# Attention, cross-attention, gated feed-forward, and a three-branch recurrent, convolution and pooling block

A Trainium2 kernel in Tile, and a series of changes to it. Each change is traced through the code, then its result is given.

The kernel streams weight units in the order of the list `units`: `w_load` brings each into a two-buffer raw ring, `w_conv` splits it into hi and lo parts in the four-buffer wh/wl ring or in room listed in `spare`, and `w_take` hands it out. Most large products are three TensorE passes over such hi and lo parts, accumulated in PSUM banks of tags "g", "a", "b" and "c", which ScalarE and VectorE read out. Background work is written as generators that `beside` queues and `tick` resumes from inside `mm3`, so the recurrence of `rwkv_steps` runs between the projections' matmuls. Phase pools such as `xa`, `ff` and `b2` follow one another on the same SBUF space, while tag "B" of pool `big` gives five large buffers across phases. Tile orders conflicting accesses through slot releases and semaphores, except that two TensorE instructions get queue order only.

## The inputs

The reference program's inputs, by name, type and shape:

~~~text
x: float32 [1, 512, 1024]
mem: float32 [1, 256, 1024]
ln_g: float32 [1, 3, 1024]
ln_b: float32 [1, 3, 1024]
mix_wo: float32 [1, 1024, 1024]
sb_win: float32 [1, 1024, 3072]
fox_win: float32 [0, 1024, 3088]
fox_bf: float32 [0, 16]
ml_win: float32 [0, 1024, 3080]
ml_bi: float32 [0, 4]
ml_bf: float32 [0, 4]
gla_win: float32 [0, 1024, 3088]
gla_wa2: float32 [0, 16, 512]
gla_ba: float32 [0, 512]
gla_norm_g: float32 [0, 256]
xa_wq: float32 [1, 1024, 1024]
xa_wkv: float32 [1, 1024, 2048]
xa_wo: float32 [1, 1024, 1024]
ffn_up: float32 [1, 1024, 5632]
ffn_conv: float32 [1, 3, 1, 5632]
ffn_conv_b: float32 [1, 5632]
ffn_down: float32 [1, 2816, 1024]
pre_norm_w_2: float32 [1, 1024]
post_norm_w_2: float32 [1, 1024]
w_in_2: float32 [1, 1024, 8320]
mu_shift_2: float32 [1, 2176]
rwkv_w0_2: float32 [1, 512]
rwkv_w_up_2: float32 [1, 64, 512]
rwkv_a0_2: float32 [1, 512]
rwkv_a_up_2: float32 [1, 64, 512]
rwkv_k_k_2: float32 [1, 512]
rwkv_k_a_2: float32 [1, 512]
rwkv_r_k_2: float32 [1, 8, 64]
rwkv_gn_w_2: float32 [1, 512]
rwkv_gn_b_2: float32 [1, 512]
vres_down_2: float32 [0, 1024, 32]
vres_mu_2: float32 [0, 32]
vres_v0_2: float32 [0, 512]
vres_up_2: float32 [0, 32, 512]
conv_w_2: float32 [1, 3, 512]
pool_w_2: float32 [1, 4, 128, 128]
pool_scale_2: float32 [1, 512]
w_branch_2: float32 [1, 3, 512, 1024]
w_out_2: float32 [1, 1024, 1024]
~~~

## The kernel

This version passes the check below. Parts that the changes do not touch are left out, as marked.

~~~python
import math
import functools
from contextlib import ExitStack
import concourse.bass as bass
import concourse.tile as tile
from concourse import mybir
from concourse._compat import with_exitstack
from concourse.masks import make_identity
F32 = mybir.dt.float32
F32R = mybir.dt.float32r
I32 = mybir.dt.int32
AF = mybir.ActivationFunctionType
ALU = mybir.AluOpType
PSUM = bass.MemoryType.PSUM
P = 128
S = 512
D = 1024
KC = D // P
NT = S // P
M = 256
HD = 64
CH = 64
NCH = S // CH
NPAIR = 8
FF = 2816
NF = FF // P
ALPHA = 2.0 ** 0.25
LN_EPS = 1e-5
RMS_EPS = 1e-6
MAGIC = 0x5F3759DF
COLS = {}
_at = 0
for _n, _w in (("ffw0", 2 * NF), ("ffw1", 2 * NF), ("ffw2", 2 * NF), ("ffb", 2 * NF), ("mu", 17), ("w0", 4), ("a0", 4),
               ("k_k", 4), ("k_a", 4), ("r_k", 4), ("gn_w", 4), ("gn_b", 4), ("cw0", 4), ("cw1", 4), ("cw2", 4),
               ("pool_scale", 4), ("inv", 16)):
    COLS[_n] = _at
    _at += _w
C0 = float(math.exp(-0.5))
GN_EPS = 64e-5
def f32(ap):
    return ap.bitcast(F32)
class Split:
    def __init__(self, hi, lo):
        self.hi, self.lo = hi, lo
WAIT = {
    "quant": 1550, "turn": 4, "sn0": 1, "sn1": 4, "sn2": 5, "sn3": 3, "st0": 5, "st1": 4, "st2": 5, "st3": 4,
    "gate": 4, "p1": 2, "p2": 5, "p3": 4, "p4": 3, "ac": 2, "tk": 2, "inv": 1, "invn": 3, "pw0": 4, "pw1": 4,
    "pw2": 6, "pw3": 7, "mx": 4, "ysp": 1, "gl": 1, "xc": 4, "x1": 1, "x2": 2, "x3": 2, "so": 2, "mp": 2, "pp": 1,
    "ss": 2, "us": 3, "ye": 4, "yo": 3, "yt": 1, "at0": 1, "at1": 1, "at2": 1, "at3": 1, "at4": 1,
    "at5": 2, "mh0": 2, "mh1": 3, "mh2": 1, "mh3": 2, "mh4": 1, "mix": 2, "as7": 2, "qa": 1650, "as": 1,
}
@with_exitstack
def model_kernel(ctx: ExitStack, tc: tile.TileContext, a: dict, out: bass.AP, dbg: dict):
    nc = tc.nc
    stop = dbg.get("stop")
    V, G, A, T = nc.vector, nc.gpsimd, nc.scalar, nc.tensor
    ctx.enter_context(tc.manual_schedule())
    const = ctx.enter_context(tc.tile_pool(name="const", bufs=1))
    wp = ctx.enter_context(tc.tile_pool(name="wp", bufs=1))
    big = ctx.enter_context(tc.tile_pool(name="big", bufs=1))
    sm = ctx.enter_context(tc.tile_pool(name="sm", bufs=1))
    psp = ctx.enter_context(tc.tile_pool(name="psp", bufs=1, space=PSUM))
    ALLS = slice(None)
    tok = lambda t: slice(t * P, (t + 1) * P)
    rows = lambda c: slice(32 * c, 32 * c + 32)
    hrow = lambda e: slice(HD * e, HD * e + HD)
    c3 = lambda x: x.rearrange("p (c t) -> p c t", t=CH)
    def bank(tag, name, shape=None):
        return psp.tile(shape or [P, S], F32, tag=tag, bufs={"g": 3, "a": 2, "b": 2, "c": 1}[tag], name=name)
    def bigt(name, shape, dt=F32R):
        return big.tile(shape, dt, tag="B", bufs=5, name=name)
    def big_split(name, shape):
        return Split(bigt(name + "h", shape), bigt(name + "l", shape))
    def sub(s, *idx):
        return Split(s.hi[idx], s.lo[idx])
    units = []
# ... lines 77 to 79 left out
    RAW, CONV = 2, 4
    raw_of = [lambda: wp.tile([P, 1024], F32, tag="wr", bufs=RAW, name="wr")]
    ahead, lo_ring = [3], [V]
    def w_load():
        i = loaded[0]
        if i >= len(units) or i >= conved[0] + RAW * len(raw_of):
            return False
        raws[i] = raw_of[i % len(raw_of)]()
        u = units[i]
        nc.sync.dma_start(raws[i] if len(u.shape) == 2 else raws[i].rearrange("p (k m) -> p k m", m=M), u)
        loaded[0] += 1
        return True
    def w_conv():
# ... lines 93 to 102 left out
        else:
            w = Split(wp.tile([P, 1024], F32R, tag="wh", bufs=CONV, name="wh"),
                      wp.tile([P, 1024], F32R, tag="wl", bufs=CONV, name="wl"))
# ... lines 106 to 112 left out
        return True
    def w_take():
        i = taken[0]
        taken[0] += 1
        while i not in ready:
            w_load()
            if not w_conv():
                assert i in ready, "no room for the weights"
        return ready.pop(i)
    def w_done(n=1):
        freed[0] += n
    def pump():
        w_load()
        if conved[0] < taken[0] + ahead[0]:
            w_conv()
        w_load()
    def view(w, k, n):
        return Split(w.hi.rearrange("p (k n) -> p k n", k=k, n=n), w.lo.rearrange("p (k n) -> p k n", k=k, n=n))
    back = []
    clock = [0]
    wait = dict(WAIT, **dbg.get("wait", {}))
    quant = [wait["qa"]]
    def tick():
        for b in list(back):
# ... lines 137 to 144 left out
    def drain():
        while back:
            tick()
    def until(done):
        while not done():
            tick()
    def beside(gen, wait=0):
        back.append([gen, wait])
    def together(*gens):
        left = [[g, 0] for g in gens]
# ... lines 155 to 165 left out
    def mm(ps, l, r, start, stop):
        T.matmul(ps, l, r, start=start, stop=stop)
        clock[0] += max(r.shape[-1], 256) / 2.4
        if clock[0] >= quant[0]:
            clock[0] = 0
            return True
        return False
    def mm3(ps, pairs, start=True, stop=True, ticks=True):
        n = len(pairs)
        for z in range(3):
            for j, (l, r) in enumerate(pairs):
                due = mm(ps, (l.hi, l.hi, l.lo)[z], (r.hi, r.lo, r.hi)[z], start=start and z == 0 and j == 0,
                         stop=stop and z == 2 and j == n - 1)
                if due and ticks:
                    tick()
    def split_from(ps, hi, lo):
        A.copy(hi, ps)
        V.tensor_tensor(lo, ps, f32(hi), ALU.subtract)
    def split_to(x, hi, lo, eng=G):
        A.copy(hi, x)
        eng.tensor_tensor(lo, x, f32(hi), ALU.subtract)
        return Split(hi, lo)
    def gemm_T(ps, w, x, t0=0, t1=S):
        wv = view(w, KC, P)
        mm3(ps, [(sub(wv, ALLS, k), sub(x, ALLS, k, slice(t0, t1))) for k in range(KC)])
    def chunk(x, n=S, tag="g"):
        ps = bank(tag, "ps_chunk")
        gemm_T(ps[:, 0:n], w_take(), x, 0, n)
        w_done()
        return ps
    def chunks_by_halves(tags, x):
        pss = [bank(t, "ps_lead") for t in tags]
        ws = [w_take() for _ in tags]
        for ps, w in zip(pss, ws):
            gemm_T(ps[:, 0:256], w, x, 0, 256)
        def rest(ps, w):
            until(lambda: len(turned) == NT)
            gemm_T(ps[:, 256:S], w, x, 256, S)
            w_done()
            return ps
        return [functools.partial(rest, ps, w) for ps, w in zip(pss, ws)]
    def rsqrt(v, eps, fill=()):
        fill = list(fill)
        n = v.shape[1]
        new = lambda name: sm.tile([P, n], F32, tag=f"rs{n}", bufs=12, name=name)
        ve, nv, y, t = new("rs_v"), new("rs_n"), new("rs_y"), new("rs_t")
        V.tensor_scalar(ve, v, eps, None, ALU.add)
        V.tensor_scalar(nv, v, eps, -0.5, ALU.add, ALU.mult)
        V.tensor_scalar(y.bitcast(I32), ve.bitcast(I32), -0.5, float(MAGIC), ALU.mult, ALU.add)
        for _ in range(3):
            if n == 1:
                V.scalar_tensor_tensor(t, y, nv, y, ALU.mult, ALU.mult)
            else:
                V.tensor_tensor(t, y, y, ALU.mult)
                V.tensor_tensor(t, t, nv, ALU.mult)
            if fill:
                fill.pop(0)()
            V.scalar_tensor_tensor(y, t, 1.5, y, ALU.add, ALU.mult)
            if fill:
                fill.pop(0)()
        while fill:
            fill.pop(0)()
        return y
    def col(name, j=0, n=1):
        o = COLS[name] + j
        return colp[:, o:o + n]
    def row_param(make, src, name):
        t = make(name, [P, D])
        nc.sync.dma_start(t, src.partition_broadcast(P))
        return t
    parts = [(0, 14), (14, 22)]
    KEEP_AT = NF - 2
    POOLS = (3, 2, 1, 0)
    def rows_units(name, *steps):
        for n, cs in steps:
            for c in cs:
                if n:
                    spare_units.add(len(units))
                units.append(a[name][n, c])
    MEM_AT = 6
    for hp in range(NPAIR):
        if hp == MEM_AT:
            for u in range(2):
                spare_units.add(len(units))
                units.append(a["memT"][4 * u:4 * u + 4].rearrange("k p m -> p k m"))
        qk = [a["w_qk"][hp], a["w_qk"][NPAIR + hp]]
        v = lambda g: [a["w_v"][g, 0], a["w_v"][g, 1]]
        units += qk + v(0) if hp == 0 else qk + v((hp + 1) // 2) if hp % 2 and hp < 7 else qk
    units += [a["w_xk"][c] for c in range(8)]
    rows_units("w_o", (0, range(4)), (1, range(4)))
    units += [a["w_xv"][n, c] for n in range(2) for c in range(4)]
    units += [a["w_xq"][c] for c in range(8)]
    rows_units("w_xo", (0, range(3)), (1, range(3)), (0, [3]), (1, [3]))
    for f0, f1 in parts:
        for c in range(f0, f1):
            if c == KEEP_AT:
                rows_units("w_dn", (1, range(f0 // 2, f1 // 2)))
            units += [a["w_ff"][j] for j in (c, NF + c)]
        if f1 == NF:
            rows_units("w_dn", (0, range(f0 // 2, f1 // 2)))
        else:
            units += [a["w_dn"][n, c] for n in range(2) for c in range(f0 // 2, f1 // 2)]
    units += [a["w_in"][16]]
    units += [a["w_in"][4 * n + p] for p in (0, 1) for n in range(3)]
    units += [a["w_in"][c + i] for i in range(4) for c in (21, 25, 17, 29)]
    merge_units = lambda n: [u for d in range(0, 8, 2)
                             for u in (a["w_in"][41 + 8 * n + d], a["w_br"][n, d // 2], a["w_in"][42 + 8 * n + d])]
    units += merge_units(1)
    units += [a["w_in"][4 * n + p] for p in (2, 3) for n in range(3)]
    units += [a["w_in"][c + i] for i in POOLS for c in (33, 37)]
    units += merge_units(2)
    units += [a["w_in"][12 + p] for p in range(4)]
    units += [a["w_in"][41 + d] for d in range(KC)] + [a["w_br"][0, d] for d in range(4)]
    rows_units("w_out", (1, range(4)), (0, range(4)))
    xT = big_split("xT", [P, KC, S])
    yT = big_split("yT", [P, NPAIR, S])
    x_raw = {}
    at_ctx = ExitStack()
    at = at_ctx.enter_context(tc.tile_pool(name="at", bufs=1))
    def att(tag, bufs, name, shape=None, dt=F32):
        return at.tile(shape or [P, S], dt, tag=tag, bufs=bufs, name=name)
    def load_x(k):
        x_raw[k] = att("w", 5, "xr")
        nc.sync.dma_start(x_raw[k], a["xT"][k])
    def conv_x(k):
        xr = x_raw.pop(k)
        A.copy(xT.hi[:, k], xr)
        V.tensor_tensor(xT.lo[:, k], xr, f32(xT.hi[:, k]), ALU.subtract)
    om = const.tile([P, 17], F32, name="om")
    oka = const.tile([P, 4], F32, name="oka")
    bd1 = const.tile([P, 2, HD], F32, name="bd1")
    bd1r = const.tile([P, 2, HD], F32R, name="bd1r")
    wup = const.tile([P, 512], F32, name="wup")
    def small_constants():
        V.tensor_scalar(om, col("mu", 0, 17), -1.0, 1.0, ALU.mult, ALU.add)
        V.tensor_scalar(oka, col("k_a", 0, 4), -1.0, 1.0, ALU.mult, ALU.add)
        nc.sync.dma_start(wup[0:64], a["w_up"])
        nc.sync.dma_start(wup[64:128], a["a_up"])
        G.memset(bd1, 0.0)
        for e in range(2):
            G.memset(bd1[hrow(e), e], 1.0)
        G.tensor_copy(bd1r, bd1)
    raw2 = [wp.tile([P, 1024], F32, tag="wr", bufs=RAW, name="wr") for _ in range(2)]
    first = [Split(wp.tile([P, 1024], F32R, tag="wh", bufs=CONV, name="wh"),
                   wp.tile([P, 1024], F32R, tag="wl", bufs=CONV, name="wl")) for _ in range(2)]
    def first_load(c, o):
        nc.sync.dma_start(raw2[c][:, o], units[c][:, o])
    def first_conv(c, o):
        A.copy(first[c].hi[:, o], raw2[c][:, o])
        V.tensor_tensor(first[c].lo[:, o], raw2[c][:, o], f32(first[c].hi[:, o]), ALU.subtract)
    FIRST = [(0, slice(0, 256)), 0, (1, slice(0, 256)), 1, (0, slice(256, 1024)), 2, (1, slice(256, 1024)), 3, 4, 5, 6, 7]
# ... lines 317 to 329 left out
    colp = const.tile([P, a["cols"].shape[1]], F32, name="colp")
    nc.sync.dma_start(colp, a["cols"])
    ident = const.tile([P, P], F32, name="ident")
    make_identity(nc, ident)
    masks = at.tile([P, 3, S], F32, name="masks")
# ... lines 335 to 338 left out
    def qk_tile(name):
        return att("qk", 7, name, dt=F32R)
    k_lo = [at.tile([P, S], F32R, name=f"kl{e}") for e in range(2)]
# ... lines 342 to 380 left out
        def scores(ps, e, i, o):
            n = (i + 1) * P
            for z, part in enumerate((k[e].hi, k[e].lo)):
                T.matmul(ps[:, o:o + n], q[e][:, tok(i)], part[:, 0:n], start=z == 0, stop=z == 1)
# ... lines 385 to 396 left out
        def group(parts):
            ps = bank("b", "ps_t", [P, 4, P])
            s = Split(att("wth", 5, "wth", dt=F32R), att("wtl", 5, "wtl", dt=F32R))
            for n, (e, i, j) in enumerate(parts):
                src, o = w[e, i]
                T.transpose(ps[:, n], src[:, o + j * P:o + (j + 1) * P], ident)
                wT.setdefault((e, j), (s, n))
            split_from(ps.rearrange("p a b -> p (a b)"), s.hi, s.lo)
# ... lines 405 to 451 left out
    for hp in range(NPAIR):
# ... lines 453 to 475 left out
        if hp < NPAIR - 1:
            drain()
        beside(attention(hp, q, k, vs[hp // 2]), wait["as"] if hp < NPAIR - 1 else wait["as7"])
    small_constants()
    quant[0] = wait["quant"]
    kT = bigt("kT", [P, 2, KC, M])
    kT = Split(kT[:, 0], kT[:, 1])
# ... lines 483 to 489 left out
    def dump(tiles):
        for k, t in enumerate(tiles):
            nc.sync.dma_start(out[k], t)
# ... lines 493 to 501 left out
    def half(t, n):
        return hres[:, t, n * 512:(n + 1) * 512]
    def row_stats(t, n):
        if n == 0:
            stats[t] = sm.tile([P, 2, 6], F32, tag="bn", bufs=4, name="bn")
        V.bn_stats(stats[t][:, n], half(t, n))
    def add_residual(ps, t, n, scale=ALPHA):
        if scale is None:
            V.tensor_tensor(half(t, n), half(t, n), ps, ALU.add)
        else:
            V.scalar_tensor_tensor(half(t, n), half(t, n), scale, ps, ALU.mult, ALU.add)
    def moments(t):
        mv = sm.tile([P, 2], F32, tag="mv", bufs=4, name="mv")
        V.bn_aggr(mv, stats[t])
        return mv
    def layer_norm(pool, t, g, b):
        mv = moments(t)
        tmp = pool.tile([P, D], F32, tag="lnt", bufs=1, name="lnt")
        def centred(o):
            o = slice(o, o + 256)
            V.scalar_tensor_tensor(tmp[:, o], hres[:, t, o], mv[:, 0:1], g[:, o], ALU.subtract, ALU.mult)
        rs = rsqrt(mv[:, 1:2], LN_EPS, [functools.partial(centred, o) for o in range(0, D, 256)])
        for n in range(2):
            cs = slice(512 * n, 512 * n + 512)
            V.scalar_tensor_tensor(half(t, n), tmp[:, cs], rs, b[:, cs], ALU.mult, ALU.add)
    def to_T(src, hT, t, c, diag=None):
        ps = bank("b", "ps_hT", [P, 4, P])
        for k in range(4):
# ... lines 530 to 536 left out
    PLAN = [((0, 1), 0, 0, 8), ((0,), 1, 0, 8), ((1,), 1, 0, 8)] + [((t,), n, 0, 8) for t in (2, 3) for n in range(2)]
    PLAN2 = [((0, 1), 0, 0, 8), ((2,), 0, 0, 8)] + [((t,), 1, 0, 8) for t in range(3)] + [((3,), n, 0, 8) for n in range(2)]
    def gemm_rows(x, finish, room, plan=PLAN, kept=()):
        ws = {}
        if room:
            spare.extend(room)
            ahead[0] = 4
        else:
            ws.update(kept)
        pss = {}
        for step in plan:
            if callable(step):
                step()
                continue
            ts, n, k0, k1 = step
            for k in range(k0, k1):
                if (n, k // 2) not in ws:
                    ws[n, k // 2] = view(w_take(), 2, 512)
                for t in ts:
                    if k == 0:
                        pss[t, n] = bank("g", "ps_rows")
                    mm3(pss[t, n], [(sub(x(k), ALLS, tok(t)), sub(ws[n, k // 2], ALLS, k % 2))], start=k == 0, stop=k == 7)
                if k % 2 and n == 0 and ts[-1] == 3:
                    w_done()
            if len(ws) == 8:
                lo_ring[0] = G
            if k1 == 8:
                for t in ts:
                    finish(t, n, pss.pop((t, n)))
        ahead[0], lo_ring[0] = 3, V
    def run_ahead(room):
        spare.extend(room)
        ahead[0] = 8
    def kept_units():
        return {(1, k): view(w_take(), 2, 512) for k in range(4)}
    def spare_in(h, l):
        h, l = (x.rearrange("p a b -> p (a b)").rearrange("p (u n) -> p u n", n=1024) for x in (h, l))
        return [Split(h[:, i], l[:, i]) for i in range(4)]
    turned = set()
    def turn(src, hT, t, diag=None):
        for c in range(2):
            to_T(src, hT(), t, c, diag)
            if c == 0:
                yield
        turned.add(t)
    xa_ctx = ExitStack()
    xa = xa_ctx.enter_context(tc.tile_pool(name="xa", bufs=1))
    def four(name, shape, dt=F32):
        return xa.tile(shape, dt, tag="four", bufs=2, name=name)
    gb1, gb = [], []
    xa_big = lambda name: xa.tile([P, KC, S], F32R, tag="hT", bufs=2, name=name)
    hT = Split(xa_big("h1Th"), xa_big("h1Tl"))
    def finish_norm(pool, gb, hT):
        def finish(t, n, ps):
            add_residual(ps, t, n)
            row_stats(t, n)
            if n == 1:
                layer_norm(pool, t, *gb)
                beside(turn(hres[:, t], hT, t), wait["turn"])
        return finish
    def eight(name, shape):
        return xa.tile(shape, F32R, tag="eight", bufs=2, name=name)
    gemm_rows(lambda k: sub(yT, ALLS, k), finish_norm(xa, gb1, lambda: hT),
              spare_in(eight("wxh", [P, 8, 512]), eight("wxl", [P, 8, 512])),
              PLAN2[:2] + [lambda: gb1.extend(row_param(four, a[n][0], n) for n in ("ln_g", "ln_b"))] + PLAN2[2:])
    vm = eight("vm", [P, 2, 2, D])
    vm = Split(vm[:, 0], vm[:, 1])
    for n in range(2):
        ws = [view(w_take(), 2, 512) for _ in range(4)]
        pss = [bank(t, "ps_v2") for t in ("gg", "gc")[n]]
        for k in range(KC):
            for m in range(2):
                mm3(pss[m], [(sub(memT, ALLS, k, tok(m)), sub(ws[k // 2], ALLS, k % 2))], start=k == 0, stop=k == KC - 1)
            if k % 2:
                w_done()
        for m in range(2):
            d = (ALLS, m, slice(n * 512, (n + 1) * 512))
            split_from(pss[m], vm.hi[d], vm.lo[d])
    if stop == "h1":
        dump([hres[:, t] for t in range(NT)])
        xa_ctx.close()
        return
    qT = big_split("qT", [P, KC, S])
    oT, attended = {}, set()
    def memory_head(h):
        pT = Split(four("pTh", [P, 2, S], F32R), four("pTl", [P, 2, S], F32R))
        prs = []
        for t0 in (0, 2):
            ps = bank("a", "ps_z", [P, 2, M])
            for u in range(2):
                mm3(ps[:, u], [(sub(qT, ALLS, 2 * h + c, tok(t0 + u)), sub(kT, ALLS, 2 * h + c)) for c in range(2)],
                    ticks=False)
            mx, nm, sums, ri = (sm.tile([P, 2], F32, tag=n, bufs=4, name=n) for n in ("mx", "nm", "sums", "ri"))
            V.reduce_max(mx, ps, mybir.AxisListType.X)
            V.tensor_scalar(nm, mx, -1.0 / 16, None, ALU.mult)
            e = xa.tile([P, 2, M], F32, tag="e", bufs=2, name="e")
# ... lines 633 to 656 left out
    def in_turn(gens, n):
        for i in range(n):
            while len(gens) == i:
                yield
            yield from gens[i]
            yield wait["mh4"]
    heads = []
    until(lambda: len(turned) == NT)
    turned.clear()
    for c in range(KC):
        ps = chunk(hT)
        split_from(ps, qT.hi[:, c], qT.lo[:, c])
        if c % 2:
            heads.append(memory_head(c // 2))
            if c == 1:
                beside(in_turn(heads, 4))
    def after_heads():
        drain()
        gb.extend(row_param(four, a[n][1], n) for n in ("ln_g", "ln_b"))
    room = spare_in(xa_big("wxh"), xa_big("wxl"))
    h2 = {}
    def h2T():
        if not h2:
            h2["t"] = big_split("h2T", [P, KC, S])
        return h2["t"]
    def oT_of(k):
        until(lambda: k in attended)
        return oT[k]
    gemm_rows(oT_of, finish_norm(xa, gb, h2T), room,
              [((0, 1), 0, 0, 6), ((0,), 1, 0, 6), after_heads, ((0, 1), 0, 6, 8), ((0,), 1, 6, 8)] + PLAN[2:])
    hT = h2T()
    if stop == "h2":
        dump([hres[:, t] for t in range(NT)])
        xa_ctx.close()
        return
    xa_ctx.close()
    ff_ctx = ExitStack()
    ff = ff_ctx.enter_context(tc.tile_pool(name="ff", bufs=1))
    ff_row = lambda n, s: ff.tile(s, F32, name=n)
    ln_g, ln_b = (row_param(ff_row, a[n][2], n) for n in ("ln_g", "ln_b"))
    pre = row_param(ff_row, a["pre_w"][0], "pre")
    dram = ctx.enter_context(tc.tile_pool(name="dram", bufs=1, space=bass.MemoryType.DRAM))
    x2 = dram.tile([NT, P, D], F32, name="x2")
    h3 = {}
    def h3T():
        if not h3:
            h3["t"] = big_split("h3T", [P, KC, S])
        return h3["t"]
    gv = {}
    gv_big = {}
    def conv(j, ps):
        cw = lambda r: col(f"ffw{r}", j)
        c = ff.tile([P, S], F32, tag="c", bufs=6, name="c")
        A.activation(c, ps, AF.Identity, scale=cw(2), bias=col("ffb", j))
        for r in (1, 0):
            V.scalar_tensor_tensor(c[:, 2 - r:S], ps[:, 0:S - 2 + r], cw(r), c[:, 2 - r:S], ALU.mult, ALU.add)
        return c
    def gated(f, cg, cv):
        end = f == NF - 1
        A.activation(cg, cg, AF.Gelu_apprx_tanh)
        (V if end else G).tensor_tensor(cv, cg, cv, ALU.mult)
        yield wait["gl" if end else "gate"]
        if f < 8:
            if f % 4 == 0:
                gv_big[f // 4] = bigt("gvb", [P, 4, 2, S])
            g = gv_big[f // 4][:, f % 4]
        else:
            g = ff.tile([P, 2, S], F32R, tag="gv", bufs=8, name="gv")
        gv[f] = split_to(cv, g[:, 0], g[:, 1], V if end else G)
    until(lambda: {0, 1} <= turned)
    lead = chunks_by_halves("ggga", hT)
    for pi, (f0, f1) in enumerate(parts):
        if pi:
            run_ahead(spare_in(bigt("wxh", [P, 8, 512]), bigt("wxl", [P, 8, 512])))
        for f in range(f0, f1):
# ... lines 732 to 734 left out
            for isv in range(2):
                ps = lead.pop(0)() if lead else chunk(hT)
                cs.append(conv(f + NF * isv, ps))
            beside(gated(f, *cs))
        last = pi == 1
        def gated_of(f):
            until(lambda: f in gv)
            return gv[f]
        def finish_down(t, n, ps):
            add_residual(ps, t, n, None if last else ALPHA)
            if last:
                row_stats(t, n)
                if n == 1:
                    layer_norm(ff, t, ln_g, ln_b)
                    if stop != "x2":
                        beside(second_in(t, *second_norm(t)), wait[f"sn{t}"])
        def second_norm(t):
            nc.sync.dma_start(x2[t], hres[:, t])
            ms = sm.tile([P, 2], F32, tag="ms2", bufs=4, name="ms")
            hp = ff.tile([P, D], F32, tag="hp", bufs=2, name="hp")
            for n in range(2):
                cs = slice(512 * n, 512 * n + 512)
                sq = ff.tile([P, 512], F32, tag="sq", bufs=2, name="sq")
                A.activation(sq, half(t, n), AF.Square, accum_out=ms[:, n:n + 1])
                G.tensor_tensor(hp[:, cs], half(t, n), pre[:, cs], ALU.mult)
            return ms, hp
        def second_in(t, ms, hp):
            ms2 = sm.tile([P, 1], F32, tag="ms", bufs=4, name="ms2")
# ... lines 763 to 767 left out
            else:
                diag = ff.tile([P, P], F32, tag="diag", bufs=1, name="diag")
                V.tensor_scalar(diag, ident, nx, None, ALU.mult)
            yield wait[f"st{t}"]
            yield from turn(hp, h3T, t, diag)
        if last:
            turned.clear()
            gemm_rows(lambda k: gated_of(f0 + k), finish_down, (), kept=kept)
        else:
            for n in range(2):
                pss = [bank(t, "ps_d") for t in ("aabb" if n == 0 else "gggc")]
                for f in range(f0, f1):
                    if (f - f0) % 2 == 0:
                        w = view(w_take(), 2, 512)
                    for t in range(NT):
                        mm3(pss[t], [(sub(gated_of(f), ALLS, tok(t)), sub(w, ALLS, (f - f0) % 2))], start=f == f0, stop=f == f1 - 1)
                    if (f - f0) % 2:
                        w_done()
                for t in range(NT):
                    finish_down(t, n, pss[t])
    if stop == "x2":
        dump([hres[:, t] for t in range(NT)])
        ff_ctx.close()
        return
    until(lambda: {0, 1} <= turned)
    hT = h3T()
    lead = chunks_by_halves("ggga", hT)
    until(lambda: len(turned) == NT)
    drain()
    ff_ctx.close()
    b2 = ctx.enter_context(tc.tile_pool(name="b2", bufs=1))
    def slot(name, shape=None, dt=F32):
        return b2.tile(shape or [P, S], dt, tag="p", bufs=20, name=name)
    def temp(name, shape=None, dt=F32):
        return b2.tile(shape or [P, S], dt, tag="e", bufs=6, name=name)
    def double(name):
        return b2.tile([P, NT, 4, CH], F32, tag="d", bufs=2, name=name)
    def quad(name, shape, dt=F32):
        return b2.tile(shape, dt, tag="q4", bufs=3, name=name)
    reset = b2.tile([P, NCH, CH], F32, name="reset")
    G.memset(reset, 1.0)
    G.memset(reset[:, :, 0:1], 0.0)
    tri = b2.tile([P, 2, CH], F32, name="tri")
    id64 = b2.tile([P, CH], F32, name="id64")
# ... lines 812 to 818 left out
    def proj_in():
        return lead.pop(0)() if lead else chunk(hT)
    def shifted(j, name, make):
        ps = proj_in()
        s = make(name)
        A.activation(s, ps, AF.Identity, scale=om[:, j:j + 1])
        V.scalar_tensor_tensor(s[:, 1:S], ps[:, 0:S - 1], col("mu", j), s[:, 1:S], ALU.mult, ALU.add)
        return s
    def silu(x, name, ps=False, make=temp):
        sg = make(name + "_s")
        A.activation(sg, x, AF.Sigmoid)
        (V if ps else G).tensor_tensor(sg, x, sg, ALU.mult)
        return sg
    NB2 = 2
    misc = bigt("misc", [P, 16, 2, P], F32)
    ar = misc[:, 0:8].rearrange("p (q z h) e d -> p q z (h e d)", q=2, z=2)
    vu = misc[:, 8:16]
    wa = b2.tile([P, S], F32, name="wa")
    pc = b2.tile([P, NB2, NCH, 1], F32, name="pc")
    rkv, bvs, keep = {}, {}, {}
    ycur, zss, ysplit, normed = {}, {}, set(), set()
    kr = lambda h: slice(CH * h, CH * h + CH)
    ur = lambda h: slice(CH * (1 - h), CH * (1 - h) + CH)
    sts = ar[:, :, 0].rearrange("p q (g d) -> p q g d", d=CH)
    def rwkv_pair(p, ab, abd, a21):
        r, k, v = rkv.pop(p)
        q = p % NB2
        sg, ai = slot("sg"), slot("ai")
        for z, (o, b) in enumerate(((sg, "w0"), (ai, "a0"))):
            ps = bank("b", "ps_wa")
            T.matmul(ps, wup[hrow(z), tok(p)], wa[hrow(z)], start=True, stop=True)
            A.activation(o, ps, AF.Sigmoid, bias=col(b, p))
        sq = slot("sq")
        A.activation(sq, k, AF.Square, scale=col("k_k", p))
        cs = slot("cs")
        V.tensor_tensor_scan(cs, reset.rearrange("p c t -> p (c t)"), sg, 0.0, ALU.mult, ALU.add)
        yield wait["p1"]
        ps = bank("b", "ps_ss")
        for t in range(NT):
            T.matmul(ps[:, 2 * t:2 * t + 2], sq[:, tok(t)], bd1[:, :, 0], start=True, stop=True)
        ss = sm.tile([P, 8], F32, tag="ss", bufs=2, name="ss")
        V.tensor_scalar(ss, ps[:, 0:8], 1e-24, None, ALU.max)
        ri = rsqrt(ss, 0.0)
        rb = slot("rb", [P, 8, HD])
        A.copy(rb, ri.unsqueeze(2).to_broadcast([P, 8, HD]))
        km = slot("km")
        A.activation(km, ai, AF.Identity, scale=col("k_a", p), bias=oka[:, p:p + 1])
        G.tensor_tensor(km, k, km, ALU.mult)
        dec = b2.tile([P, NCH, CH + 1], F32, tag="dec", bufs=1, name="dec")
        G.memset(dec[:, :, 0:1], 1.0)
        A.activation(dec[:, :, 1:CH + 1], c3(cs), AF.Exp, scale=-C0)
        inv = slot("inv")
        A.activation(inv, cs, AF.Exp, scale=C0)
        yield wait["p2"]
        ps = bank("b", "ps_ri")
        for t in range(NT):
            T.transpose(ps[:, tok(t)], rb[:, 2 * t:2 * t + 2].rearrange("p a b -> p (a b)"), ident)
        kk = slot("kk")
        V.scalar_tensor_tensor(kk, k, col("k_k", p), ps, ALU.mult, ALU.mult)
        rk = slot("rk")
        V.scalar_tensor_tensor(rk, r, col("r_k", p), km, ALU.mult, ALU.mult)
        rk = split_to(rk, slot("rkh", dt=F32R), slot("rkl", dt=F32R), V)
        G.tensor_copy(pc[:, q], dec[:, :, CH:CH + 1])
        V.tensor_tensor(c3(ar[:, q, 0]), c3(kk), dec[:, :, 0:CH], ALU.mult)
        G.tensor_tensor(c3(ar[:, q, 1]), c3(r), dec[:, :, 1:CH + 1], ALU.mult)
        yield wait["p3"]
        ps = bank("b", "ps_rk")
        for part in (rk.hi, rk.lo):
            T.matmul(ps, bd1r.rearrange("p a b -> p (a b)"), part, start=part is rk.hi, stop=part is rk.lo)
        bv = slot("bv")
        V.tensor_tensor(bv, ps, v, ALU.mult)
        bvs[p] = bv
        th = lambda x: x.rearrange("p (t h i) -> p t h i", t=NT, h=2)
        bt, kb = slot("bt"), double("kb")
        V.scalar_tensor_tensor(bt, kk, -1.0, ai, ALU.mult, ALU.mult)
        V.tensor_tensor(kb[:, :, 1:3], th(bt), th(inv), ALU.mult)
        G.tensor_tensor(kb[:, :, 0::3], th(km), th(inv), ALU.mult)
        kbh = double("kbh")
        by_chunk = lambda x: x.rearrange("p t (h z) i -> p (t h) (z i)", h=2)
        for o, eng in ((0, V), (4, G)):
            eng.tensor_tensor(by_chunk(kbh)[:, o:o + 4], by_chunk(kb)[:, o:o + 4],
                              pc[:, q, o:o + 4].to_broadcast([P, 4, P]), ALU.mult)
        yield wait["p4"]
        def tokens(src):
            ps = bank("b", "ps_tok", [P, 4, P])
            for t in range(NT):
                T.transpose(ps[:, t], src[:, tok(t)], ident)
            return ps
        ps = tokens(v)
        for h in range(2):
            A.copy(vu[kr(h), h::2, q], ps[kr(h)])
        aa, arr = ([slot(n, [P, NCH, CH]) for _ in range(2)] for n in ("aa", "arr"))
        for o in (0, 4):
            yield wait["tk"]
            pss = [bank("b", "ps_ac", [P, 4, 2, CH]) for _ in range(2)]
            for g in range(o, o + 4):
                for e in range(2):
                    T.matmul(pss[e][:, g - o], by_chunk(kb)[hrow(e), g], ar[hrow(e), q, :, CH * g:CH * g + CH],
                             start=True, stop=True)
            for e in range(2):
                for n, d in ((0, aa), (1, arr)):
                    V.tensor_tensor(d[e][:, o:o + 4], pss[e][:, :, n], tri[:, n:n + 1].to_broadcast([P, 4, CH]), ALU.mult)
        for e in range(2):
            for h in range(2):
                for c in range(2):
                    nc.sync.dma_start(abd[q, e, :, h, c].rearrange("t j i -> j t i"),
# ... lines 925 to 927 left out
        nc.sync.dma_start(ab[q0:q0 + 32], abd[q].rearrange("e t h c j i -> (e t h c) j i"))
        yield wait["ac"]
        at_ = slot("at", [P, NT, P])
        A.copy(at_, tokens(ar[:, q, 0]))
        yield wait["tk"]
        kbt = []
        for h in range(2):
            ps = tokens(kbh.rearrange("p t z i -> p (t z i)")[:, 512 * h:512 * h + 512])
            kbt.append(slot("kbt", [P, 4, P]))
            A.copy(kbt[h], ps)
            yield wait["tk"]
        ps = bank("a", "ps_av", [P, NT, 2, CH])
        for t in range(NT):
            for e in range(2):
                for h in range(2):
# ... lines 943 to 947 left out
    def rwkv_steps(b):
        pairs = (2 * b, 2 * b + 1)
        ab = quad("ab", [64, 32, 32])
        abd = dram.tile([NB2, 2, NT, 2, 2, 32, 32], F32, name=f"abd{b}")
        xtd = dram.tile([NB2, 2, NT, 4, 32, 32], F32, name=f"xtd{b}")
        a21 = slot("a21", [P, NB2, 8, 32])
        def prepared(p):
            while p not in rkv:
                yield
            if p % 2:
                yield wait["pp"]
            yield from rwkv_pair(p, ab, abd, a21)
        yield from together(*[prepared(p) for p in pairs])
# ... lines 961 to 965 left out
        for j in range(31):
            n = 31 - j
            tm = b2.tile([64, 256], F32, tag="tm", bufs=1, name="tm")[:, 0:(j + 1) * n].rearrange("p (c i) -> p c i", i=n)
            V.tensor_tensor(tm, ab[:, j:j + 1, j + 1:32].to_broadcast([64, j + 1, n]),
                            xt[:, 0:j + 1, j:j + 1].to_broadcast([64, j + 1, n]), ALU.mult)
            V.tensor_tensor(xt[:, 0:j + 1, j + 1:32], xt[:, 0:j + 1, j + 1:32], tm, ALU.add)
            if j % wait["invn"] == wait["invn"] - 1:
                yield wait["inv"]
        lo_ring[0] = V
        xc = quad("xc", [P, 16, CH])
        G.memset(xc[:, :, 0:32], 0.0)
        nc.sync.dma_start(xtd.rearrange("q e t c j i -> (q e t c) j i"), xt)
        for c in range(4):
            nc.sync.dma_start(xc[rows(c), :, 32 * (c % 2):32 * (c % 2) + 32],
                              xtd[:, :, :, c].rearrange("q e t j i -> j (q e t) i"))
        yield wait["xc"]
        xn, t1 = slot("xn", [P, 16, 32]), slot("t1", [P, 16, 32])
        V.transpose(xn, xc[:, :, 0:32])
        yield wait["x1"]
        def blocks(l, r, of, to):
            ps = bank("b", "ps_x", [P, 16, 32])
            for n in range(16):
                for h in range(2):
                    T.matmul(ps[rows(2 * h + to), n], l[rows(2 * h + of), n], r[rows(2 * h + of), n], start=True, stop=True)
            return ps
        ps = blocks(a21.rearrange("p q n i -> p (q n) i"), xn, 0, 1)
        A.copy(t1[rows(1)], ps[rows(1)])
        V.tensor_copy(t1[rows(3)], ps[rows(3)])
        yield wait["x2"]
        ps = blocks(t1, xc[:, :, 32:64], 1, 0)
        A.copy(xc[rows(0), :, 32:64], ps[rows(0)])
        V.tensor_copy(xc[rows(2), :, 32:64], ps[rows(2)])
        yield wait["x3"]
        w1, mt = {}, {}
        def chunk_solve(p):
# ... lines 1001 to 1041 left out
        for p in pairs:
            chunk_solve(p)
            yield wait["so"]
        for p in pairs:
            chunk_maps(p)
            chunk_adds(p)
            yield wait["mp"]
        for g in range(1, NCH - 1):
            ps = bank("c", "ps_st", [P, NB2, CH])
# ... lines 1051 to 1069 left out
        mv = sm.tile([P, 2, 2, NT, 2], F32, tag="gmv", bufs=2, name="gmv")
        for e in range(2):
            for q in range(2):
                for t in range(NT):
                    bs = sm.tile([P, 6], F32, tag="gbs", bufs=4, name="gbs")
# ... lines 1075 to 1079 left out
        va = sm.tile([P, 2, 2, NT], F32, tag="gva", bufs=2, name="gva")
# ... lines 1081 to 1095 left out
    def new_y(name):
        ysplit.clear()
        ycur["t"] = bigt(name, [P, 2, 4, S])
    def y_split(i, x):
        yield wait["ysp"]
        split_to(x, ycur["t"][:, 0, i], ycur["t"][:, 1, i])
        ysplit.add(i)
    def rwkv_out(p):
        while p not in zss:
            yield
        o = temp("yo")
        V.scalar_tensor_tensor(o, bvs[p], col("gn_b", p), zss.pop(p), ALU.add, ALU.mult)
        yield wait["yo"]
        ya[p] = split_to(o, slot("yah", dt=F32R), slot("yal", dt=F32R))
    def short_conv(i):
# ... lines 1111 to 1123 left out
        beside(y_split(i, y), 1)
    def pool(i, pw):
        x = temp("pu")
        A.copy(x, proj_in())
        pooled = {}
        beside(pool_window(i, x, pooled))
        zs = silu(proj_in(), "pz", ps=True)
        beside(pool_mix(i, pw, pooled, zs), wait["mix"])
    def pool_window(i, x, pooled):
        win = 2 << i
# ... lines 1134 to 1145 left out
    def pool_mix(i, pw, pooled, zs):
        while not pooled:
            yield
        yield wait["mx"]
        ps = bank("b", "ps_mix")
        mm3(ps, [(sub(pw, ALLS, i), pooled["h"])], ticks=False)
        V.scalar_tensor_tensor(zs, ps, col("pool_scale", i), zs, ALU.mult, ALU.mult)
        yield from y_split(i, zs)
    def gate(g):
        A.activation(g, proj_in(), AF.Sigmoid)
        return g
    def merge(n):
        if "t" not in mT:
            mT["t"] = bigt("merged", [P, KC, S], F32)
        merged = mT["t"]
        y = [sub(Split(ycur["t"][:, 0], ycur["t"][:, 1]), ALLS, i) for i in range(4)] if n else ya
        for d in range(KC):
            g = gate(temp("gate")) if n else gates[:, d]
            if d % 2 == 0:
                w = w_take()
            wv = Split(*[x.rearrange("p (c k n) -> p c k n", c=2, k=4) for x in (w.hi, w.lo)])
            if n:
                until(lambda: len(ysplit) == 4)
            ps = bank("g", "ps_br")
            mm3(ps, [(sub(wv, ALLS, d % 2, k), y[k]) for k in range(4)])
            if d % 2:
                w_done()
            if n == 1:
                V.tensor_tensor(merged[:, d], ps, g, ALU.mult)
            else:
                V.tensor_tensor(g, ps, g, ALU.mult)
                G.tensor_tensor(merged[:, d], merged[:, d], g, ALU.add)
            if n == 0 and d > 1:
                fin(d - 2)
        if n == 0:
            fin(KC - 2)
            fin(KC - 1)
# ... lines 1183 to 1188 left out
    def rwkv_all():
        for b in range(2):
            yield from rwkv_steps(b)
    def rwkv_in(b):
        for p in (2 * b, 2 * b + 1):
            rkv[p] = tuple(shifted(4 * n + p, "rkv"[n], slot) for n in range(3))
    beside(rwkv_all())
    rwkv_in(0)
    new_y("yb")
    for i in range(4):
        short_conv(i)
    merge(1)
    rwkv_in(1)
    pw_raw = temp("pw_raw", [P, 4, P])
# ... lines 1203 to 1205 left out
    new_y("yp")
    for i in POOLS:
        pool(i, pw)
    merge(2)
    for p in range(4):
        z = shifted(12 + p, "z", temp)
        zss[p] = silu(z, "z", make=slot)
        if p < 2:
            until(lambda: p in normed)
            beside(rwkv_out(p), 2)
    gates = bigt("gates", [P, KC, S], F32)
    for d in range(KC):
        gate(gates[:, d])
    drain()
    if stop == "ya":
# ... lines 1221 to 1226 left out
    def fin(d):
        m = mT["t"][:, d]
        mg[d] = Split(mgh[:, d], slot("mgl", dt=F32R))
        A.copy(mg[d].hi, m)
        V.tensor_tensor(mg[d].lo, m, f32(mg[d].hi), ALU.subtract)
# ... lines 1232 to 1238 left out
    def load_xr():
        for t in range(NT):
            xr[t] = [slot("xr") for _ in range(2)]
            for z in range(2):
                nc.sync.dma_start(xr[t][z], x2[t][:, 512 * z:512 * z + 512])
    def finish_out(t, n, ps):
        cs = slice(512 * n, 512 * n + 512)
        if n == 0:
            stats[t] = sm.tile([P, 2, 6], F32, tag="bn", bufs=4, name="bn")
        V.bn_stats(stats[t][:, n], ps)
        if n == 1:
            mv = moments(t)
            ms = sm.tile([P, 1], F32, tag="ms", bufs=4, name="ms")
            V.scalar_tensor_tensor(ms, mv[:, 0:1], mv[:, 0:1], mv[:, 1:2], ALU.mult, ALU.add)
        o = oh[t, n] = temp("oh")
        def scaled(z):
            z = slice(z, z + 512 // (1 + n))
            V.tensor_tensor(o[:, z], ps[:, z], post[:, cs][:, z], ALU.mult)
# ... lines 1257 to 1266 left out
def pack(inputs):
# ... lines 1268 to 1270 left out
    def cols(w):
        k, n = w.shape
        return w.reshape(k // P, P, n // P, P).transpose(2, 1, 0, 3).reshape(n // P, P, k)
    def rows(w, n, kc):
        k, m = w.shape
        return w.reshape(k // (P * kc), kc, P, m // n, n).transpose(3, 0, 2, 1, 4).reshape(m // n, k // (P * kc), P, kc * n)
    def tok(x):
        return x.T.reshape(x.shape[1] // P, P, x.shape[0])
    x, mem = i["x"][0], i["mem"][0]
# ... lines 1280 to 1310 left out
def build(nc, arrays, out_shape, dbg):
    args = {n: nc.dram_tensor(f"in_{n}_dram", v.shape, mybir.dt.from_np(v.dtype), kind="ExternalInput").ap()
            for n, v in arrays.items()}
    out = nc.dram_tensor("out_0_dram", out_shape, F32, kind="ExternalOutput").ap()
    with tile.TileContext(nc) as tc:
        model_kernel(tc, args, out, dbg)
def kernel(**inputs):
    import concourse.bacc as _bacc
    from concourse.bass_utils import run_bass_kernel_spmd as _run
    nc = _bacc.Bacc("TRN2", target_bir_lowering=False, num_devices=1)
    arrays = pack(inputs)
    build(nc, arrays, (1, S, D), {})
    r = _run(nc, [{f"in_{n}_dram": v for n, v in arrays.items()}], core_ids=[0])
    return r.results[0]["out_0_dram"]
~~~

## The check

Each version is built for the chip and then run in the instruction-level simulator with its race detector on. The run must end, and the outputs must be finite and agree with the reference within bounds. A version can fail by a data race (a PSUM bank conflict among them), a semaphore race, a deadlock, NaN or inf, wrong values, a read of memory that it has not written, or a refusal by the build. The simulator fills memory that was never written with NaN and refuses most reads of bytes that still belong to an earlier tile. Tile gives a tile its slot at its first write; tiles of one tag take their slots in the order in which the code first writes them, while other ready work may be reordered; a deadlock over slots is found when the kernel is built.

## Change 1, to the kernel above

~~~diff
--- before.py
+++ after.py
@@ -43,9 +43,9 @@
     def __init__(self, hi, lo):
         self.hi, self.lo = hi, lo
 WAIT = {
-    "quant": 1550, "turn": 4, "sn0": 1, "sn1": 4, "sn2": 5, "sn3": 3, "st0": 5, "st1": 4, "st2": 5, "st3": 4,
-    "gate": 4, "p1": 2, "p2": 5, "p3": 4, "p4": 3, "ac": 2, "tk": 2, "inv": 1, "invn": 3, "pw0": 4, "pw1": 4,
-    "pw2": 6, "pw3": 7, "mx": 4, "ysp": 1, "gl": 1, "xc": 4, "x1": 1, "x2": 2, "x3": 2, "so": 2, "mp": 2, "pp": 1,
+    "quant": 1550, "turn1": 9, "turn2": 6, "sn0": 1, "sn1": 4, "sn2": 3, "sn3": 3, "st0": 5, "st1": 4, "st2": 5, "st3": 4,
+    "gate": 4, "p1": 2, "p2": 5, "p3": 4, "p4": 3, "ac": 2, "tk": 2, "inv": 1, "invn": 2, "pw0": 4, "pw1": 4,
+    "pw2": 6, "pw3": 7, "mx": 4, "ysp": 1, "gl": 1, "xc": 10, "x1": 1, "x2": 2, "x3": 2, "so": 2, "mp": 2, "pp": 1,
     "ss": 2, "us": 3, "ye": 4, "yo": 3, "yt": 1, "at0": 1, "at1": 1, "at2": 1, "at3": 1, "at4": 1,
     "at5": 2, "mh0": 2, "mh1": 3, "mh2": 1, "mh3": 2, "mh4": 1, "mix": 2, "as7": 2, "qa": 1650, "as": 1,
 }
@@ -273,8 +273,9 @@
     units += merge_units(1)
     units += [a["w_in"][4 * n + p] for p in (2, 3) for n in range(3)]
     units += [a["w_in"][c + i] for i in POOLS for c in (33, 37)]
+    units += [a["w_in"][12 + p] for p in (0, 1)]
     units += merge_units(2)
-    units += [a["w_in"][12 + p] for p in range(4)]
+    units += [a["w_in"][12 + p] for p in (2, 3)]
     units += [a["w_in"][41 + d] for d in range(KC)] + [a["w_br"][0, d] for d in range(4)]
     rows_units("w_out", (1, range(4)), (0, range(4)))
     xT = big_split("xT", [P, KC, S])
@@ -586,27 +587,28 @@
     gb1, gb = [], []
     xa_big = lambda name: xa.tile([P, KC, S], F32R, tag="hT", bufs=2, name=name)
     hT = Split(xa_big("h1Th"), xa_big("h1Tl"))
-    def finish_norm(pool, gb, hT):
+    def finish_norm(pool, gb, hT, turn_wait):
         def finish(t, n, ps):
             add_residual(ps, t, n)
             row_stats(t, n)
             if n == 1:
                 layer_norm(pool, t, *gb)
-                beside(turn(hres[:, t], hT, t), wait["turn"])
+                beside(turn(hres[:, t], hT, t), wait[turn_wait])
         return finish
     def eight(name, shape):
         return xa.tile(shape, F32R, tag="eight", bufs=2, name=name)
-    gemm_rows(lambda k: sub(yT, ALLS, k), finish_norm(xa, gb1, lambda: hT),
+    gemm_rows(lambda k: sub(yT, ALLS, k), finish_norm(xa, gb1, lambda: hT, "turn1"),
               spare_in(eight("wxh", [P, 8, 512]), eight("wxl", [P, 8, 512])),
               PLAN2[:2] + [lambda: gb1.extend(row_param(four, a[n][0], n) for n in ("ln_g", "ln_b"))] + PLAN2[2:])
     vm = eight("vm", [P, 2, 2, D])
     vm = Split(vm[:, 0], vm[:, 1])
     for n in range(2):
-        ws = [view(w_take(), 2, 512) for _ in range(4)]
         pss = [bank(t, "ps_v2") for t in ("gg", "gc")[n]]
         for k in range(KC):
+            if k % 2 == 0:
+                w = view(w_take(), 2, 512)
             for m in range(2):
-                mm3(pss[m], [(sub(memT, ALLS, k, tok(m)), sub(ws[k // 2], ALLS, k % 2))], start=k == 0, stop=k == KC - 1)
+                mm3(pss[m], [(sub(memT, ALLS, k, tok(m)), sub(w, ALLS, k % 2))], start=k == 0, stop=k == KC - 1)
             if k % 2:
                 w_done()
         for m in range(2):
@@ -682,7 +684,7 @@
     def oT_of(k):
         until(lambda: k in attended)
         return oT[k]
-    gemm_rows(oT_of, finish_norm(xa, gb, h2T), room,
+    gemm_rows(oT_of, finish_norm(xa, gb, h2T, "turn2"), room,
               [((0, 1), 0, 0, 6), ((0,), 1, 0, 6), after_heads, ((0, 1), 0, 6, 8), ((0,), 1, 6, 8)] + PLAN[2:])
     hT = h2T()
     if stop == "h2":
@@ -910,7 +912,7 @@
         aa, arr = ([slot(n, [P, NCH, CH]) for _ in range(2)] for n in ("aa", "arr"))
         for o in (0, 4):
             yield wait["tk"]
-            pss = [bank("b", "ps_ac", [P, 4, 2, CH]) for _ in range(2)]
+            pss = [bank("a", "ps_ac", [P, 4, 2, CH]) for _ in range(2)]
             for g in range(o, o + 4):
                 for e in range(2):
                     T.matmul(pss[e][:, g - o], by_chunk(kb)[hrow(e), g], ar[hrow(e), q, :, CH * g:CH * g + CH],
@@ -936,7 +938,7 @@
             kbt.append(slot("kbt", [P, 4, P]))
             A.copy(kbt[h], ps)
             yield wait["tk"]
-        ps = bank("a", "ps_av", [P, NT, 2, CH])
+        ps = bank("c", "ps_av", [P, NT, 2, CH])
         for t in range(NT):
             for e in range(2):
                 for h in range(2):
@@ -1206,8 +1208,9 @@
     new_y("yp")
     for i in POOLS:
         pool(i, pw)
-    merge(2)
     for p in range(4):
+        if p == 2:
+            merge(2)
         z = shifted(12 + p, "z", temp)
         zss[p] = silu(z, "z", make=slot)
         if p < 2:
~~~

The change splits the turn wait, retunes waits, takes the vm weights as needed, moves ps_ac to bank tag "a" and ps_av to "c", and puts the first two z projections before merge(2). Two things are to be checked: whether w_take meets units in the order of the moved calls, and whether the "a" and "c" banks are released before ps_ac, ps_av and ps_st reuse them.

`units` now lists the z weights `a["w_in"][12]` and 13, then the twelve entries of `merge_units(2)`, then 14 and 15. The loop calls `shifted` for p = 0 and 1, runs `merge(2)` at `if p == 2:`, then calls `shifted` twice more. Inside merge each pair of d takes gate, branch, gate, which is the order w_in, w_br, w_in of the list. The vm loop takes its four units per n in the old order, at k = 0, 2, 4, 6, with one `w_done()` each. Every take meets its own unit.

Tag "a" has two banks and `pss` uses both. The fourth lead holds one, but it is v of pair 0, and `while p not in rkv:` keeps that pair back until `shifted` has read it. The four `V.tensor_tensor` reads follow their matmuls with no yield between, so o = 4 waits only for work already issued. Bank "c" was last used by `"gggc"`, which `finish_down` reads. `ps_st` is reached only after `yield from together(` has run both pairs to their end, past `ps_av`.

Verdict: it passes the check.

Result: the version passed the check.

## Change 2, to the kernel above

~~~diff
--- before.py
+++ after.py
@@ -936,7 +936,7 @@
             kbt.append(slot("kbt", [P, 4, P]))
             A.copy(kbt[h], ps)
             yield wait["tk"]
-        ps = bank("a", "ps_av", [P, NT, 2, CH])
+        ps = bank("c", "ps_av", [P, NT, 2, CH])
         for t in range(NT):
             for e in range(2):
                 for h in range(2):
@@ -1206,8 +1206,9 @@
     new_y("yp")
     for i in POOLS:
         pool(i, pw)
-    merge(2)
     for p in range(4):
+        if p == 2:
+            merge(2)
         z = shifted(12 + p, "z", temp)
         zss[p] = silu(z, "z", make=slot)
         if p < 2:
~~~

The change moves ps_av from bank tag "a" to "c" and calls merge(2) after the second of the four z projections instead of before the first. Two things are to be checked: whether w_take hands shifted and merge(2) the weights each expects from units, and whether the single "c" bank is released between ps_av and ps_st without a circular wait.

`units` still lists the twelve entries of `merge_units(2)` first and `a["w_in"][12 + p]` for all four p after them; the diff leaves that list alone. `w_take` hands units out strictly by its counter. The loop now calls `shifted` for p = 0 and 1 before `merge(2)`, so these receive `a["w_in"][57]`, a gate weight, and `a["w_br"][2, 0]`. The shift of two runs through merge: d = 0 gates with 58 and uses 59 as its branch weight, d = 1 gates with `a["w_br"][2, 1]`, and d = 6 and 7 end on `a["w_in"][12]` and 13. Only p = 2 and 3 get their own weights, 14 and 15.

Sixteen units are taken either way, and each is a [P, 1024] tile that `gemm_T` and merge view at will, so no assertion or shape check stops it. Two z gates and all of `merge(2)` come from foreign weights.

Tag "c" has one bank, and `ps_st` comes only after `yield from together(` has ended both pairs with their `ps_av`. No circle arises there; the products are finite and false.

Verdict: it gives wrong values.

Result: the version gave wrong values.

~~~text
output 0 (1, 512, 1024): relative error 6.567e-01 (under 2e-2 is asked for); farthest at (0, 19, 501): 0.9233239889144897 for -4.706144332885742
~~~

## Change 3, to the kernel above

~~~diff
--- before.py
+++ after.py
@@ -754,7 +754,7 @@
             hp = ff.tile([P, D], F32, tag="hp", bufs=2, name="hp")
             for n in range(2):
                 cs = slice(512 * n, 512 * n + 512)
-                sq = ff.tile([P, 512], F32, tag="sq", bufs=2, name="sq")
+                sq = ff.tile([P, 512], F32, tag="sq", bufs=1, name="sq")
                 A.activation(sq, half(t, n), AF.Square, accum_out=ms[:, n:n + 1])
                 G.tensor_tensor(hp[:, cs], half(t, n), pre[:, cs], ALU.mult)
             return ms, hp
@@ -772,6 +772,8 @@
             yield from turn(hp, h3T, t, diag)
         if last:
             turned.clear()
+            lead_w = ff.tile([P, 2, 1024], F32R, name="lead_w")
+            spare.append(Split(lead_w[:, 0], lead_w[:, 1]))
             gemm_rows(lambda k: gated_of(f0 + k), finish_down, (), kept=kept)
         else:
             for n in range(2):
~~~

The change gives sq one buffer and appends a new ff tile, lead_w, to spare before the gemm_rows call under `if last:`. Two things are to be checked: whether the spare entry backed by lead_w is taken only by a unit that is written and read while ff's bytes are still its own, and whether one sq buffer serves successive Square activations without a circular wait.

After the w_dn entries the next indices in `spare_units` come from `rows_units("w_out", (1, range(4)), (0, range(4)))`; `a["w_in"][16]` and the other leads are not flagged and use the wh/wl ring. The four entries given by `run_ahead` go to the four units of `kept`. So lead_w waits in `spare` for the first w_out unit, at the end of the kernel.

By then `ff_ctx.close()` has passed and b2 stands on ff's bytes. b2 cannot be written until lead_w is released, which follows the w_out matmuls. The first writes to b2 on ScalarE and VectorE stop there. Conversions use these engines too, as `first_conv` prints, and `tc.manual_schedule()` keeps each engine's instructions in written order, so the next ones stand behind. Both wr buffers (`RAW` is 2) stay held and the DMA in `w_load` gets none. No further unit arrives, w_out's included, lead_w is never written, and b2 never gets its bytes.

sq has no printed reader: its one buffer passes between Square activations of one engine in order and adds nothing to the circle.

Verdict: it deadlocks.

Result: the version deadlocked.

~~~text
DeadlockException: Deadlock detected!
Tile wr_7048 (needed by I-7049, InstDMACopy from kernel.py::89) is waiting for a slot of tag 'wr' (without tag= or offset=, a tile's tag is its name) of pool 'wp' (bufs=2); all of that tag's slots are held by wr_6766, wr_6780.
If the tiles on a line above must be live at the same time, raise bufs= for their tag or give some of them another tag.
  line 1324, in kernel: build(nc, arrays, (1, S, D), {})
  line 1317, in build: with tile.TileContext(nc) as tc:
~~~

## Change 4, on top of change 1

~~~diff
--- before.py
+++ after.py
@@ -43,7 +43,7 @@
     def __init__(self, hi, lo):
         self.hi, self.lo = hi, lo
 WAIT = {
-    "quant": 1550, "turn1": 9, "turn2": 6, "sn0": 1, "sn1": 4, "sn2": 3, "sn3": 3, "st0": 5, "st1": 4, "st2": 5, "st3": 4,
+    "quant": 1550, "turn1": 6, "turn2": 6, "sn0": 1, "sn1": 4, "sn2": 5, "sn3": 3, "st0": 5, "st1": 4, "st2": 5, "st3": 4,
     "gate": 4, "p1": 2, "p2": 5, "p3": 4, "p4": 3, "ac": 2, "tk": 2, "inv": 1, "invn": 2, "pw0": 4, "pw1": 4,
     "pw2": 6, "pw3": 7, "mx": 4, "ysp": 1, "gl": 1, "xc": 10, "x1": 1, "x2": 2, "x3": 2, "so": 2, "mp": 2, "pp": 1,
     "ss": 2, "us": 3, "ye": 4, "yo": 3, "yt": 1, "at0": 1, "at1": 1, "at2": 1, "at3": 1, "at4": 1,
@@ -193,17 +193,18 @@
         gemm_T(ps[:, 0:n], w_take(), x, 0, n)
         w_done()
         return ps
-    def chunks_by_halves(tags, x):
+    def chunks_by_halves(tags, x, spares=0):
         pss = [bank(t, "ps_lead") for t in tags]
         ws = [w_take() for _ in tags]
         for ps, w in zip(pss, ws):
             gemm_T(ps[:, 0:256], w, x, 0, 256)
-        def rest(ps, w):
+        def rest(ps, w, ring):
             until(lambda: len(turned) == NT)
             gemm_T(ps[:, 256:S], w, x, 256, S)
-            w_done()
+            if ring:
+                w_done()
             return ps
-        return [functools.partial(rest, ps, w) for ps, w in zip(pss, ws)]
+        return [functools.partial(rest, ps, w, i >= spares) for i, (ps, w) in enumerate(zip(pss, ws))]
     def rsqrt(v, eps, fill=()):
         fill = list(fill)
         n = v.shape[1]
@@ -265,8 +266,9 @@
             rows_units("w_dn", (0, range(f0 // 2, f1 // 2)))
         else:
             units += [a["w_dn"][n, c] for n in range(2) for c in range(f0 // 2, f1 // 2)]
-    units += [a["w_in"][16]]
-    units += [a["w_in"][4 * n + p] for p in (0, 1) for n in range(3)]
+    rows_of_in = [a["w_in"][16]] + [a["w_in"][4 * n + p] for p in (0, 1) for n in range(3)]
+    spare_units.update(range(len(units), len(units) + 1))
+    units += rows_of_in
     units += [a["w_in"][c + i] for i in range(4) for c in (21, 25, 17, 29)]
     merge_units = lambda n: [u for d in range(0, 8, 2)
                              for u in (a["w_in"][41 + 8 * n + d], a["w_br"][n, d // 2], a["w_in"][42 + 8 * n + d])]
@@ -559,12 +561,10 @@
                     mm3(pss[t, n], [(sub(x(k), ALLS, tok(t)), sub(ws[n, k // 2], ALLS, k % 2))], start=k == 0, stop=k == 7)
                 if k % 2 and n == 0 and ts[-1] == 3:
                     w_done()
-            if len(ws) == 8:
-                lo_ring[0] = G
             if k1 == 8:
                 for t in ts:
                     finish(t, n, pss.pop((t, n)))
-        ahead[0], lo_ring[0] = 3, V
+        ahead[0] = 3
     def run_ahead(room):
         spare.extend(room)
         ahead[0] = 8
@@ -756,7 +756,7 @@
             hp = ff.tile([P, D], F32, tag="hp", bufs=2, name="hp")
             for n in range(2):
                 cs = slice(512 * n, 512 * n + 512)
-                sq = ff.tile([P, 512], F32, tag="sq", bufs=2, name="sq")
+                sq = ff.tile([P, 512], F32, tag="sq", bufs=1, name="sq")
                 A.activation(sq, half(t, n), AF.Square, accum_out=ms[:, n:n + 1])
                 G.tensor_tensor(hp[:, cs], half(t, n), pre[:, cs], ALU.mult)
             return ms, hp
@@ -774,6 +774,8 @@
             yield from turn(hp, h3T, t, diag)
         if last:
             turned.clear()
+            lead_w = ff.tile([P, 2, 1024], F32R, name="lead_w")
+            spare.append(Split(lead_w[:, 0], lead_w[:, 1]))
             gemm_rows(lambda k: gated_of(f0 + k), finish_down, (), kept=kept)
         else:
             for n in range(2):
@@ -793,7 +795,7 @@
         return
     until(lambda: {0, 1} <= turned)
     hT = h3T()
-    lead = chunks_by_halves("ggga", hT)
+    lead = chunks_by_halves("gggaa", hT, 1)
     until(lambda: len(turned) == NT)
     drain()
     ff_ctx.close()
~~~

The change adds a fifth lead chunk, backs the first lead weight with lead_w through spare, gives sq one buffer, drops the lo_ring switch in gemm_rows, and retunes two waits. Two things are to be checked: whether lead_w keeps its bytes until rest's last matmul, ff_ctx.close() notwithstanding, and whether spare_units and the conditional w_done keep freed equal to the ring buffers actually released.

`spare_units.update(range(len(units), len(units) + 1))` flags one index, that of `a["w_in"][16]`. The four `run_ahead` entries serve the four kept w_dn units, so lead_w meets exactly this unit. `ws = [w_take() for _ in tags]` has it converted before `ff_ctx.close()`. Its last readers are the 24 matmuls of the first `rest`, issued after the close, and b2's writes on those bytes wait for them. These matmuls need lead_w, the ps_lead bank held since the first half, and hT, which `until(lambda: len(turned) == NT)` has seen turned. None of that lies in b2, so the release comes without a circle.

Five units are taken: index 0 sits in lead_w, indices 1 to 4 fill the four wh/wl buffers. `i >= spares` is false for 0 and true for the other four, so `freed` rises by four for four ring buffers, each after its own second `gemm_T`. The kept w_dn units likewise get no `w_done()`. No `rest` needs a further conversion, so the full ring empties in turn. The fifth lead, r of pair 1, holds the second "a" bank of `ps_ac`; its `rest` is 24 matmuls of 256 columns, at most two ticks, while pair 0 yields waits of 2 + 5 + 4 + 3 + 2 ticks before `ps_ac`.

Verdict: it passes the check.

Result: the version passed the check.

## Change 5, on top of change 4

~~~diff
--- before.py
+++ after.py
@@ -43,8 +43,8 @@
     def __init__(self, hi, lo):
         self.hi, self.lo = hi, lo
 WAIT = {
-    "quant": 1550, "turn1": 6, "turn2": 6, "sn0": 1, "sn1": 4, "sn2": 5, "sn3": 3, "st0": 5, "st1": 4, "st2": 5, "st3": 4,
-    "gate": 4, "p1": 2, "p2": 5, "p3": 4, "p4": 3, "ac": 2, "tk": 2, "inv": 1, "invn": 2, "pw0": 4, "pw1": 4,
+    "quant": 1550, "turn1": 7, "turn2": 6, "sn0": 1, "sn1": 4, "sn2": 5, "sn3": 3, "st0": 5, "st1": 4, "st2": 5, "st3": 4,
+    "gate": 4, "p1": 2, "p2": 5, "p3": 6, "p4": 3, "ac": 2, "tk": 2, "inv": 1, "invn": 2, "pw0": 4, "pw1": 4,
     "pw2": 6, "pw3": 7, "mx": 4, "ysp": 1, "gl": 1, "xc": 10, "x1": 1, "x2": 2, "x3": 2, "so": 2, "mp": 2, "pp": 1,
     "ss": 2, "us": 3, "ye": 4, "yo": 3, "yt": 1, "at0": 1, "at1": 1, "at2": 1, "at3": 1, "at4": 1,
     "at5": 2, "mh0": 2, "mh1": 3, "mh2": 1, "mh3": 2, "mh4": 1, "mix": 2, "as7": 2, "qa": 1650, "as": 1,
@@ -795,7 +795,7 @@
         return
     until(lambda: {0, 1} <= turned)
     hT = h3T()
-    lead = chunks_by_halves("gggaa", hT, 1)
+    lead = chunks_by_halves("ggga", hT)
     until(lambda: len(turned) == NT)
     drain()
     ff_ctx.close()
@@ -914,7 +914,7 @@
         aa, arr = ([slot(n, [P, NCH, CH]) for _ in range(2)] for n in ("aa", "arr"))
         for o in (0, 4):
             yield wait["tk"]
-            pss = [bank("a", "ps_ac", [P, 4, 2, CH]) for _ in range(2)]
+            pss = [bank("b", "ps_ac", [P, 4, 2, CH]) for _ in range(2)]
             for g in range(o, o + 4):
                 for e in range(2):
                     T.matmul(pss[e][:, g - o], by_chunk(kb)[hrow(e), g], ar[hrow(e), q, :, CH * g:CH * g + CH],
~~~

The change returns the second lead to four chunks with the default spares of zero, moves ps_ac back to bank tag "b", and retunes turn1 and p3. Two things are to be checked: whether each w_done in rest answers a unit held in the wh/wl ring, given spare_units and lead_w, and whether two "b" banks serve ps_ac beside their other users without a circular wait.

In the version it starts from, `spare_units` flags `a["w_in"][16]` and lead_w stands in `spare`; both remain. `chunks_by_halves("ggga", hT)` takes four units, one in lead_w and three in wh/wl. With `spares` 0, `i >= spares` holds for all, so `rest` calls `w_done()` four times for three ring buffers. From there `freed` allows five conversions where `CONV` gives four.

A plain chunk hides this: one unit taken plus `ahead[0]` of 3 makes four. In merge the branch weight is held over two d while a gate's chunk runs, so 2 + 3 makes five. The fifth lo subtraction waits for a wl buffer, released first by that chunk's z = 2 matmuls, the readers of `l.lo`. Ticks inside `mm3` set `rwkv_steps` matmuls ahead of these on TensorE, and they need results that come only behind the subtraction. TensorE stops and no wl buffer returns. The fifth raw tile and the next hold both wr buffers, so `w_load` stops too.

`ps_ac` fills two "b" banks and its four reads follow without a yield; that place holds.

Verdict: it deadlocks.

Result: the version deadlocked.

~~~text
DeadlockException: Deadlock detected!
Tile wr_10432 (needed by I-10433, InstDMACopy from kernel.py::89) is waiting for a slot of tag 'wr' (without tag= or offset=, a tile's tag is its name) of pool 'wp' (bufs=2); all of that tag's slots are held by wr_10382, wr_10414.
Tile wl_10429 (needed by I-10431, InstTensorTensor from kernel.py::110) is waiting for a slot of tag 'wl' (without tag= or offset=, a tile's tag is its name) of pool 'wp' (bufs=4); all of that tag's slots are held by wl_10299, wl_10327, wl_10379, wl_10411.
If the tiles on a line above must be live at the same time, raise bufs= for their tag or give some of them another tag.
  line 1327, in kernel: build(nc, arrays, (1, S, D), {})
  line 1320, in build: with tile.TileContext(nc) as tc:
~~~
